# A change to a kernel

A Trainium2 kernel in raw Bass. Each change is traced through the code before it is run; then its result is given, and at the end why.

## The inputs

From the reference program:

~~~python
D_MODEL = 1024
BATCH = 1
SEQ = 256
DEPTH = 2
MIX_A = D_MODEL // 2
RET_HEADS = 4
RET_HEAD_DIM = (D_MODEL - MIX_A) // RET_HEADS
RET_WIDTH = RET_HEADS * RET_HEAD_DIM
IN_COLS = 2 * MIX_A + 4 * RET_WIDTH
CONV_WIDTH = 31
RET_CHUNK = 128
ROPE_BASE = 10000.0
S5_GROUP = 16
S5_GROUPS = D_MODEL // S5_GROUP
S5_STATE = 64
D_FF = 4 * D_MODEL
N_EVEN = (DEPTH + 1) // 2
N_ODD = DEPTH // 2
EPS = 1e-6
N_A_LAYERS = DEPTH // 2
N_B_LAYERS = DEPTH - N_A_LAYERS
SSM_EXPAND = 2
D_INNER = SSM_EXPAND * D_MODEL
SSM_HEAD_DIM = 64
SSM_HEADS = D_INNER // SSM_HEAD_DIM
SSM_GROUPS = 4
SSM_HPG = SSM_HEADS // SSM_GROUPS
D_STATE = 128
CONV_WIDTH_2 = 4
CONV_CH = D_INNER + 2 * SSM_GROUPS * D_STATE
SSM_IN = D_INNER + CONV_CH + SSM_HEADS
CHUNK = 128
ATT_HEADS = 16
KV_HEADS = 4
HEAD_DIM = 64
Q_PER_KV = ATT_HEADS // KV_HEADS
ATT_WIDTH = ATT_HEADS * HEAD_DIM
KV_WIDTH = KV_HEADS * HEAD_DIM
WINDOW = 128
BLOCK = WINDOW
ROPE_THETA = 10000.0
PLE_DIM = 256
def setup_inputs(seed=0):
    out = dict(first_inputs(seed))
    for name, value in second_inputs(seed + 1).items():
        if name != "x":
            out[name + "_2"] = value
    return out
def setup_inputs(seed=0):
    import zlib
    import numpy as np
    out = dict(_drawn_inputs(seed))
    spreads = {}
    factors = {'conv_b': 8.0,
     'cln_g': 5.84,
     'cln_b': 8.0,
     's5_lam_re': 64.0,
     'ssm_conv_b_2': 2.882,
     'kv_norm_w_2': 7.831,
     'k_norm_w_2': 8.0,
     'attn_norm_w_2': 8.0,
     'q_norm_w_2': 8.0,
     'attn_sinks_2': 64.0,
     'ple_norm_w_2': 8.0}
    for name, (base, spread) in spreads.items():
        noise = np.random.default_rng([zlib.crc32(name.encode()), seed]).standard_normal(out[name].shape)
        drawn = base * np.exp(spread * noise) if base else spread * noise
        out[name] = jnp.asarray(drawn.astype(out[name].dtype))
    for name, factor in factors.items():
        out[name] = (out[name] * factor).astype(out[name].dtype)
    return out
~~~

## The kernel

This version passes the check below. Parts that the changes do not touch are left out, as marked.

~~~python
from contextlib import ExitStack
import numpy as np
import concourse.bass as bass
from concourse import mybir
F32 = mybir.dt.float32
F32R = mybir.dt.float32r
I32 = mybir.dt.int32
ALU = mybir.AluOpType
ACT = mybir.ActivationFunctionType
AX = mybir.AxisListType
P = 128
D = 1024
DT = D // P
T = 256
# ... lines 15 to 22 left out
FT = FF // P
# ... lines 24 to 52 left out
SHIFT_M, SCALE_M, GATE_M, SHIFT_F, SCALE_F, GATE_F = range(6)
# ... lines 54 to 97 left out
STACKS = [
# ... lines 99 to 101 left out
    [("cln_g", 4), ("cln_b", 4), ("norm_f", 8), ("ssm_norm_w_2", 8), ("kv_norm_w_2", 8), ("attn_norm_w_2", 8),
     ("ple_norm_w_2", 16), ("ssm_gnorm_w_2", 16), ("c", 8), ("k_norm_w_2", 1), ("q_norm_w_2", 1)],
]
def weight_plan():
# ... lines 106 to 120 left out
    phase("ssm_out", [("ssm_out", k, n) for k in range(2) for n in range(4)])
# ... lines 122 to 126 left out
    phase("attn_out", [("attn_out", 0, n) for n in range(4)])
# ... lines 128 to 130 left out
SPLIT_LO = {"fc1_0": "vector", "glu": "vector", "fc1_1": "vector", "fc2_1": "vector", "xbc": "vector", "z": "vector",
            "ssm_out": "vector", "ple_gate_0": "vector", "q": "vector", "gate": "vector",
            "attn_out": "vector", "ple_gate_1": "vector"}
SPLIT_SETS = (("fc1_0", 8), ("glu", 4), ("fc1_1", 8), ("fc2_1", 16), ("xbc", 8), ("ssm_out", 16), ("ple_gate_0", 8), ("q", 8),
              ("attn_out", 8), ("ple_gate_1", 8))
# ... lines 136 to 150 left out
def program(nc, dram, out):
    plan, first_block = weight_plan()
# ... lines 153 to 157 left out
    with ctx:
# ... lines 159 to 166 left out
        def sem(name):
            return ctx.enter_context(nc.semaphore(name))
# ... lines 169 to 175 left out
        gains = sb("gains", [P, 4, DT])
        xT = sb("xT", [P, DT, T])
        hT = sb_both("hT", [P, DT, T])
        sq = sb_both("sq", [P, DT, T])
        rstd = sb("rstd", [P, T])
# ... lines 181 to 184 left out
        hid = big[:, :].rearrange("p (t n) -> p t n", t=FT)
# ... lines 186 to 206 left out
        def col(name, n=None):
            for s, rows in enumerate(STACKS):
                at = 0
                for row, count in rows:
                    if row == name:
                        return cols[:, s, at:at + count] if n is None else cols[:, s, at + n:at + n + 1]
                    at += count
            raise KeyError(name)
        def mod(layer, which, n=None):
# ... lines 216 to 222 stand in the diff
        s5_near = w_high_plain[:, :, :, :].rearrange("p s a b -> p s (a b)").rearrange("p s (q x) -> p s q x", q=4)
        const_here = sem("const_here")
        tables_here = sem("tables_here")
        w_high_ready = sem("w_high_ready")
        w_low_vector = sem("w_low_vector")
# ... lines 228 to 235 left out
        x_ready = sem("x_ready")
# ... lines 237 to 245 left out
        sq_ready = sem("sq_ready")
        stat_ready = sem("stat_ready")
        rstd_ready = sem("rstd_ready")
        hn_ready = sem("hn_ready")
# ... lines 250 to 337 left out
        zs_ready = sem("zs_ready")
        y_psum = sem("y_psum")
        y_skipped = sem("y_skipped")
        y_gated = sem("y_gated")
        group_sq = sem("group_sq")
        group_stat = sem("group_stat")
# ... lines 344 to 349 stand in the diff
        qk2_stat = sem("qk2_stat")
        qk2_rstd = sem("qk2_rstd")
        qk2_normed = sem("qk2_normed")
        qk2_swapped = sem("qk2_swapped")
        qk2_ready = sem("qk2_ready")
        k_both_ready = sem("k_both_ready")
# ... lines 356 to 417 left out
        h_perm = mix_flat.rearrange("p (k n) -> p k n", k=DT)
        h_rows = big[0:NCH, :].rearrange("s (g j c) -> s g j c", g=GROUPS, j=L)
        u_in = hT[:, :, :].rearrange("p a b -> p (a b)").rearrange("p (g s) -> p g s", g=GROUPS)
        state, at = carve(more, 0, 2, GROUPS, NCH)
        e_rows = [more[:, 4096 + 512 * n:4608 + 512 * n] for n in range(2)]
        turns_in = [sq[:, :, :].rearrange("p a b -> p (a b)").rearrange("p (t x) -> p t x", t=4),
# ... lines 424 to 441 left out
        ple_prod, at = carve(more, at, DT, T)
# ... lines 443 to 483 left out
        ple_gate, at = carve(ada_w_flat, at, 2, 2 * T)
# ... lines 485 to 494 left out
        ready, left, first_unit = [], [], {}
# ... lines 496 to 499 left out
        def units(phase, blocks_each, leaves):
            first_unit[phase] = len(ready)
            for n, leave in enumerate(leaves):
                ready.append(first_block.get(phase, 0) + (n + 1) * blocks_each)
                left.append(leave)
        units("w_in", 1, [(sg_ready, 1), (a_ready, 1), (sg_ready, 2), (a_ready, 2)]
              + [(qk_copied, n + 1) for n in range(4)] + [(v_ready, 1), (v_ready, 2), (g_ready, 1), (g_ready, 2)])
        units("w_out", 1, [(x_ready, n + 1) for n in range(4)])
        units("fc1_0", 1, [(hid_relu, n + 1) for n in range(16)])
        units("fc2_0", 4, [(x_ready, 4 + n + 1) for n in range(4)])
        units("s5_in", 1, [(s5_e, n + 1) for n in range(8)])
        units("s5_out", 2, [(s5_z, n + 1) for n in range(4)])
        units("glu", 1, [x for n in range(4) for x in ((glu_sig, n + 1), (glu_mul, n + 1))])
        units("fc1_1", 1, [(hid_relu, 16 + n + 1) for n in range(16)])
        units("fc2_1", 4, [(x_ready, 12 + n + 1) for n in range(4)])
        units("xbc", 1, [(xbc_copied, n + 1) for n in range(XBC_UNITS)])
        units("z", 1, [(zs_ready, n + 1) if kind == "z" else (group_rstd_ready, n + 1) for kind, n in Z_UNITS])
        for n in range(8):
            ready[first_unit["z"] + Z_UNITS.index(("z", n))] = first_block["z"] + n + 1
        units("ssm_out", 1, [(x_ready, 20 + n + 1) for n in range(4)])
        for n in range(4):
            ready[first_unit["ssm_out"] + n] += 4
        for layer, version in ((0, 7), (1, 9)):
            if layer == 1:
                units("kv", 1, [(qk2_copied, 1), (v2_ready, 1)])
                units("q", 1, [(qk2_copied, 2 + n) for n in range(4)])
                units("gate", 1, [(g2_ready, n + 1) if kind == "gate" else (o_ready, n + 1) for kind, n in ATT_UNITS])
                for n in range(4):
                    ready[first_unit["gate"] + ATT_UNITS.index(("gate", n))] = first_block["gate"] + n + 1
                units("attn_out", 1, [(x_ready, 28 + n + 1) for n in range(4)])
# ... lines 530 to 536 stand in the diff
            return PS[u % FIRST_BANKS] if u < first else PS[(u - first) % BANKS]
        def left_before(u):
            first = first_unit["s5_in"]
            if u < first:
                return left[u - FIRST_BANKS] if u >= FIRST_BANKS else None
            return left[u - BANKS] if u >= first + BANKS else None
        block = ctx.enter_context(nc.Block())
        @block.sync
        def _(sp):
            sp.dma_start(const[:, 0:FIRST], dram["const"][:, 0:FIRST]).then_inc(const_here, 16)
            sp.dma_start(cols[:, :, :], dram["cols"]).then_inc(cols_here, 16)
            sp.dma_start(xT[:, :, :], dram["x"]).then_inc(x_here, 16)
# ... lines 549 to 614 left out
        def _(act):
# ... lines 616 to 621 left out
            def round_to(end):
                while split_next[0] < len(split_order) and split_order[split_next[0]] < end:
                    c = split_next[0]
                    b = split_order[c]
                    act.wait_ge(w_here[b % RING], here[b])
                    near_read = b - first_block["glu"]
                    if near_read in (0, 1):
                        act.wait_ge(blocks_done, first_block["glu"] - 2 * (1 - near_read))
                    elif c >= 2:
                        act.wait_ge(blocks_done, split_order[c - 2] + 1)
                    for half in range(2):
                        ks = slice(4 * half, 4 * half + 4)
                        nc.scalar.activation(w_high[:, c % 2, ks], ring[:, b % RING, ks], ACT.Copy)\
                            .then_inc(w_high_ready, 1)
                    split_next[0] += 1
            def round_tiles(dst, src, bias=None):
                if bias is None:
                    ins = nc.scalar.activation(rounded(dst), src, ACT.Copy)
                else:
                    ins = nc.scalar.activation(rounded(dst), src, ACT.Identity, bias=bias, scale=1.0)
                ins.then_inc(a_high, 1)
            def round_normed(count):
                for k in range(DT):
                    act.wait_ge(hn_ready, count + k + 1)
                    round_tiles(sq[:, k], hT[:, k])
            def unit(phase, n):
                u = first_unit[phase] + n
                round_to(ready[u] + 1)
                act.wait_ge(blocks_done, ready[u])
                return pair(bank_of(u))
# ... lines 652 to 654 left out
            nc.scalar.activation(c_spread[:, :, PIECES - 1], col("c"), ACT.Silu).then_inc(c_ready, 1)
            def log_and_exp():
                nc.scalar.preload_act_table_set("natural_log_exp_and_others")
            normed_before = (0, 8, 16, 24, 32, 32, 40, 48, 64)
            def norm_squares(i, version):
                log_and_exp()
                for p in range(4):
                    if version == 0:
                        act.wait_ge(x_here, 16)
                    else:
                        act.wait_ge(x_ready, 4 * (version - 1) + p + 1)
                    if p == 0 and i > 0:
                        act.wait_ge(stat_ready, i)
                    nc.scalar.activation(squares(i)[:, 2 * p:2 * p + 2], xT[:, 2 * p:2 * p + 2], ACT.Square)\
                        .then_inc(sq_ready, 1)
            def norm_rstd(i):
                act.wait_ge(stat_ready, i + 1)
                if i > 0:
                    act.wait_ge(hn_ready, normed_before[i])
                link(nc.scalar.activation(lnv[:, :], STAT[:, 0:T], ACT.Ln, bias=eps, scale=1.0 / D))
                nc.scalar.activation(rstd[:, :], lnv[:, :], ACT.Exp, scale=-0.5).then_inc(rstd_ready, 1)
            def norm_stats(i, version):
                norm_squares(i, version)
                norm_rstd(i)
            def shift(i, layer, which):
                for k in range(DT):
                    act.wait_ge(hn_ready, 8 * i + k + 1)
                    dst, src = hT[:, k], hT[:, k]
# ... lines 683 to 685 left out
                    nc.scalar.activation(dst, src, ACT.Identity, bias=mod(layer, which, k), scale=1.0)\
# ... lines 687 to 695 left out
            norm_stats(0, 0)
# ... lines 697 to 699 left out
            for j in range(2):
                ps = unit("w_in", 2 * j)
                if j:
                    act.wait_ge(a_ready, 1)
                nc.scalar.activation(sgate, ps, ACT.Sigmoid).then_inc(sg_ready, 1)
                modulation_row(PIECES + 2 * j)
                modulation_row(PIECES + 2 * j + 1)
            for j in range(4):
                ps = unit("w_in", 4 + j)
# ... lines 709 to 712 left out
            for j in range(2):
                ps = unit("w_in", 8 + j)
                nc.scalar.activation(vnat[:, :, NB * j:NB * j + NB], ps, ACT.Copy).then_inc(v_ready, 1)
                modulation_row(PIECES + 8 + j)
            for j in range(2):
                ps = unit("w_in", 10 + j)
                nc.scalar.activation(gsilu[:, 2 * j:2 * j + 2], ps, ACT.Silu).then_inc(g_ready, 1)
                modulation_row(PIECES + 10 + j)
            log_and_exp()
            for h in range(HEADS):
                act.wait_ge(ret_psum, h + 1)
                nc.scalar.activation(ret[:, h], MISC[2][:, 0:T], ACT.Copy)
                nc.scalar.activation(ret_sq[:, h % 2], MISC[2][:, 0:T], ACT.Square).then_inc(ret_copied, 1)
# ... lines 726 to 736 left out
            nc.scalar.activation(sq[:, 0:MT], conv, ACT.Square).then_inc(cen_sq, 1)
            act.wait_ge(ln_psum, 2)
            link(nc.scalar.activation(lnv[:, :], STAT[:, 0:T], ACT.Ln, bias=eps, scale=1.0 / MIX))
            nc.scalar.activation(rstd[:, :], lnv[:, :], ACT.Exp, scale=-0.5).then_inc(ln_rstd, 1)
            act.wait_ge(s5_args, 1)
            nc.scalar.activation(s5_mag, s5_a, ACT.Exp).then_inc(s5_fun, 1)
            for k in range(MT):
                act.wait_ge(ln_scaled, k + 1)
                nc.scalar.activation(mixT[:, k], conv[:, k], ACT.Silu, bias=col("cln_b", k), scale=1.0)\
# ... lines 746 to 749 left out
            def relu_unit(phase, n):
                nc.scalar.activation(hid[:, 2 * n:2 * n + 2], unit(phase, n), ACT.Relu).then_inc(hid_relu, 1)
            def square_unit(n):
                act.wait_ge(hid_relu, n + 1)
                a = hid[:, 2 * n:2 * n + 2]
                nc.scalar.activation(a, a, ACT.Square).then_inc(hid_ready, 1)
# ... lines 756 to 772 left out
            for p in range(4):
                modulation_row(24 + p)
                if p == 2:
                    round_to(first_block["fc1_0"] + 2)
            norm_stats(1, 1)
            for k in range(DT):
                act.wait_ge(hn_ready, 8 * 1 + k + 1)
                round_tiles(sq[:, k], hT[:, k], mod(0, SHIFT_F, k))
# ... lines 781 to 808 left out
            nc.scalar.activation(shrink[:, :, 1:NCH], s5_a.unsqueeze(2).to_broadcast([P, GROUPS, NCH - 1]), ACT.Exp,
# ... lines 810 to 812 left out
            norm_stats(2, 2)
# ... lines 814 to 821 left out
            def copy_e(n):
                act.wait_ge(blocks_done, ready[first_unit["s5_in"] + n])
# ... lines 824 to 827 left out
            for n in range(8):
                if n < 7:
                    copy_e(n + 1)
                ps = bank_of(first_unit["s5_in"] + n)
# ... lines 832 to 836 left out
            def copy_states(n):
                act.wait_ge(turned_out, n + 1)
                if n >= 2:
                    act.wait_ge(blocks_done, ready[first_unit["s5_out"] + n - 2])
# ... lines 841 to 845 left out
            def gelu(n):
                act.wait_ge(blocks_done, ready[first_unit["s5_out"] + n])
                dst = z_cols[:, n // 2, :, 64 * (n % 2):64 * (n % 2) + 64].rearrange("p j (a c) -> p a j c", c=GC)
                src = bank_of(first_unit["s5_out"] + n)[:, :].rearrange("p (a j c) -> p a j c", a=4, j=L)
                nc.scalar.activation(dst, src, ACT.Gelu_apprx_tanh).then_inc(s5_z, 1)
            def round_z(half):
                for n in (2 * half, 2 * half + 1):
                    act.wait_ge(z_ready, 2 * half + 2)
                    round_tiles(sq[:, 2 * n:2 * n + 2], mixT[:, 2 * n:2 * n + 2])
# ... lines 855 to 861 left out
            round_to(first_block["glu"] + 1)
# ... lines 863 to 867 left out
            for n in range(4):
                ps = unit("glu", 2 * n)
                if n:
                    act.wait_ge(glu_mul, n)
                nc.scalar.activation(glu_gate, ps, ACT.Sigmoid).then_inc(glu_sig, 1)
            round_to(first_block["fc1_1"] + 1)
            norm_stats(3, 3)
            for k in range(DT):
                act.wait_ge(hn_ready, 8 * 3 + k + 1)
                round_tiles(sq[:, k], hT[:, k], mod(1, SHIFT_F, k))
            for n in range(17):
                if n < 16:
                    relu_unit("fc1_1", n)
                if n >= 1:
                    act.wait_ge(hid_ready, 16 + n)
                    round_tiles(hid_high[:, 2 * n - 2:2 * n], hid[:, 2 * n - 2:2 * n])
            round_to(first_block["xbc"] + 1)
            act.wait_ge(small_here, 16)
            nc.scalar.activation(rounded(dt_w_high), dt_w, ACT.Copy).then_inc(dt_w_rounded, 1)
            norm_stats(4, 4)
# ... lines 888 to 890 left out
            norm_stats(5, 5)
            round_normed(32)
            act.wait_ge(pad_zero, 1)
            for m in range(XBC_UNITS):
                ps = unit("xbc", m)
# ... lines 896 to 900 left out
                for i in range(2):
                    tile = 16 + 2 * m + i if m < 4 else 2 * (m - 4) + i
                    ins = nc.scalar.activation(convolved[:, m % 2, T * i:T * i + T], ps[:, i], ACT.Copy,
                                               scale=col("ssm_conv_w_2", 72 + tile))
# ... lines 905 to 910 left out
                def silu(m):
                    act.wait_ge(xbc_conv, m + 1)
                    for i in range(2):
                        tile = 16 + 2 * m + i if m < 4 else 2 * (m - 4) + i
                        dst = bc_tiles[:, 2 * m + i] if m < 4 else xs[:, tile]
                        ins = nc.scalar.activation(dst, convolved[:, m % 2, T * i:T * i + T], ACT.Silu,
                                                   bias=col("ssm_conv_b_2", tile), scale=1.0)
# ... lines 918 to 921 left out
            log_and_exp()
# ... lines 923 to 925 left out
            def group_squared(g):
# ... lines 927 to 929 left out
                nc.scalar.activation(group_squares[:, 4 * (g % 2):4 * (g % 2) + 4], xs[:, 4 * g:4 * g + 4], ACT.Square)\
                    .then_inc(group_sq, 1)
            def group_root(g):
# ... lines 933 to 935 left out
                ps = bank_of(first_unit["z"] + Z_UNITS.index(("group", g)))
# ... lines 937 to 939 left out
            def round_group(g):
                for t in range(4 * g, 4 * g + 4):
                    act.wait_ge(y_ready, t + 1)
                    round_tiles(y_high[:, t], xs[:, t])
            decays(0)
            decays(1)
            for n in range(8):
                ps = unit("z", Z_UNITS.index(("z", n)))
                nc.scalar.activation(zs[:, 2 * n:2 * n + 2], ps, ACT.Silu).then_inc(zs_ready, 1)
                log_and_exp()
# ... lines 950 to 954 left out
                if n == 6:
                    round_to(first_block["ssm_out"] + 1)
# ... lines 957 to 960 left out
            round_to(first_block["ssm_out"] + 2)
            group_squared(3)
            group_root(2)
            round_to(first_block["ssm_out"] + 3)
            round_group(2)
            group_root(3)
# ... lines 967 to 985 stand in the diff
            round_normed(56)
            def head_norm(m):
                ps = unit("kv", 0) if m == 0 else unit("q", m - 1)
                if m >= 2:
                    act.wait_ge(qk2_stat, m - 1)
                nc.scalar.activation(head_sq2[:, 2 * (m % 2):2 * (m % 2) + 2], ps, ACT.Square)
                nc.scalar.activation(qk2[:, 2 * m:2 * m + 2], ps, ACT.Copy).then_inc(qk2_copied, 1)
                if m == 0:
                    ps = unit("kv", 1)
# ... lines 995 to 1026 left out
            def round_output(t):
                act.wait_ge(o_ready, t + 1)
                round_tiles(att_high[:, t], mixT[:, t])
            def gate_silu(n):
                nc.scalar.activation(g2[:, 2 * n:2 * n + 2], unit("gate", ATT_UNITS.index(("gate", n))), ACT.Silu)\
                    .then_inc(g2_ready, 1)
                log_and_exp()
# ... lines 1034 to 1037 left out
                    gate_silu((t + 1) // 2)
                if t + 1 < ATT_TILES:
                    exponents(t + 1)
                copy_turned(t)
                if t >= 2:
                    round_output(t - 2)
            round_to(first_block["attn_out"] + 2)
            round_output(ATT_TILES - 2)
            round_output(ATT_TILES - 1)
            embedding(1, 8, 8)
            for n in range(4):
                act.wait_ge(x_psum, n + 1)
                nc.scalar.activation(out_rows[:, :, NB * n:NB * n + NB], pair(bank_of(first_unit["final"] + n)),
                                     ACT.Copy).then_inc(out_copied, 1)
        @block.tensor
        def _(pe):
            def start_unit(phase, n):
                u = first_unit[phase] + n
                if left_before(u):
# ... lines 1057 to 1091 left out
            def project(phase, n, x, arrived=None, unit=None):
                ps = pair(start_unit(phase, n if unit is None else unit))
# ... lines 1094 to 1114 left out
            def swept(phase, n, unit=None):
                b = first_block[phase] + n
                ps = pair(start_unit(phase, n if unit is None else unit))
                high, low = w_high[:, split_place[b] % 2], rounded(ring[:, b % RING])
                x_high, x_low = rounded(sq[:, :, :]), rounded(hT[:, :, :])
# ... lines 1120 to 1165 left out
                if n < ADA_PIECES:
                    turn, slot = divmod(n - PIECES, ADA_SLOTS)
                    pe.wait_ge(ada_here[slot], 16 * (turn + 1))
                    last = partial_rows(piece, ada_slots[slot])
                last.then_inc(ada_parts, 1)
# ... lines 1171 to 1177 stand in the diff
                for k in range(DT):
                    if k % 2 == 0:
# ... lines 1180 to 1186 stand in the diff
            pe.wait_ge(c_ready, 1)
            for n in range(PIECES):
                pe.wait_ge(ada0_here[n // 2], 32)
                w = (big, more)[n // 4][:, 2048 * (n % 4):2048 * (n % 4) + 2048]
                last = partial_rows(n, w.rearrange("p (k n) -> p k n", k=KB))
# ... lines 1192 to 1197 left out
            for n in range(8):
                project("w_in", n, (hT,), h_arrived(0) if n == 0 else None)
                modulation(PIECES + n)
            for n in range(8, 10):
                project_tokens("w_in", n, hT)
                modulation(PIECES + n)
            for n in range(10, 12):
                project("w_in", n, (hT,))
                modulation(PIECES + n)
            pe.wait_ge(mods_ready, 1)
            pe.wait_ge(rstd_ready, 1)
# ... lines 1209 to 1244 left out
            for k in range(MT):
                last = nc.tensor.matmul(STAT[:, 0:T], ones, sq[:, k], start=(k == 0), stop=(k == MT - 1))
# ... lines 1247 to 1255 left out
            norm_stats(1)
# ... lines 1257 to 1288 left out
            for n in range(16):
                if n == 0:
                    swept("fc1_0", 0)
                else:
                    project("fc1_0", n, (sq, hT))
# ... lines 1294 to 1308 left out
            for n in range(4):
                project_deep("fc2_0", n, 4, (hid,), lambda k: pe.wait_ge(hid_ready, k // 2 + 1) if k % 2 == 0 else None,
                             after_block)
            norm_stats(2)
# ... lines 1313 to 1402 left out
            for n in range(8):
                project("glu", n, (sq, mixT), split_arrived("glu", 2) if n == 0 else None)
            norm_stats(3)
            for n in range(16):
                if n == 0:
                    swept("fc1_1", 0)
                else:
                    project("fc1_1", n, (sq, hT))
            for n in range(4):
                project_deep("fc2_1", n, 4, (hid_high, hid), split_arrived("fc2_1", 2))
            norm_stats(4)
            norm_stats(5)
# ... lines 1415 to 1422 left out
            def spread(t):
                if t >= 2:
                    pe.wait_ge(seg_ready, t - 1)
                for h in range(2):
                    one_hot = ident[0:SSM_HEADS, 2 * t + h:2 * t + h + 1].to_broadcast([SSM_HEADS, P])
# ... lines 1428 to 1450 left out
            for m in range(XBC_UNITS):
                if m == 0:
                    swept("xbc", 0)
                else:
                    project("xbc", m, (sq, hT))
                if m == 0:
                    pe.wait_ge(small_here, 16)
                    pe.wait_ge(dt_w_low, 1)
                    for i in range(TT):
                        for k in range(KB):
                            for n, (x, w) in enumerate(((sq, dt_w_high), (hT, dt_w_high), (sq, dt_w))):
# ... lines 1462 to 1490 left out
            for n in range(8):
                project("z", n, (sq, hT), unit=Z_UNITS.index(("z", n)))
# ... lines 1493 to 1503 left out
            for kb in range(2):
                for n in range(4):
                    if kb == 0:
                        banks.append(pair(start_unit("ssm_out", n)))
                    arrived = split_arrived("ssm_out") if n == 0 else None
                    block_products("ssm_out", 4 * kb + n, (lambda k: arrived(KB * kb + k)) if arrived else None,
# ... lines 1510 to 1514 left out
            def embedding(layer, norm):
                w = start_block(f"ple_proj_{layer}", 0).rearrange("p a b -> p (a b)").rearrange(
                    "p (k n) -> p k n", k=PLE // P)
                pe.wait_ge(p_here, 16)
                for n in range(4):
                    ps = pair(start_unit(f"ple_proj_{layer}", n))
                    for i in range(2):
                        for k in range(PLE // P):
# ... lines 1523 to 1532 stand in the diff
            norm_stats(7)
            def head_stats(m):
                pe.wait_ge(qk2_copied, m + 1)
                if m >= 2:
                    pe.wait_ge(qk2_rstd, m - 1)
# ... lines 1538 to 1574 left out
            project("kv", 0, (mixT,), lambda k: pe.wait_ge(hn_ready, 48 + k + 1))
            project_tokens("kv", 1, mixT)
            head_stats(0)
            for n in range(4):
                if n == 0:
                    swept("q", 0)
                else:
                    project("q", n, (sq, hT))
# ... lines 1583 to 1585 left out
            def gate(n):
                project("gate", n, (sq, hT), unit=ATT_UNITS.index(("gate", n)))
# ... lines 1588 to 1598 left out
            for n in range(4):
                project("attn_out", n, (att_high, mixT), split_arrived("attn_out") if n == 0 else None)
            embedding(1, 8)
            for n in range(4):
                ps = pair(start_unit("final", n))
                pe.wait_ge(x_ready, 4 * 8 + n + 1)
                for t in range(TT):
                    for i in range(2):
                        last = nc.tensor.transpose(ps[:, t, P * i:P * i + P], xT[:, 2 * n + i, P * t:P * t + P], ident)
                last.then_inc(x_psum, 1)
        @block.vector
        def _(dve):
# ... lines 1611 to 1620 left out
            def lower_to(end):
                while split_next[0] < len(split_order) and split_order[split_next[0]] < end:
                    c = split_next[0]
                    b = split_order[c]
                    for half in range(2):
                        dve.wait_ge(w_high_ready, 2 * c + half + 1)
                        ks = slice(4 * half, 4 * half + 4)
                        w = ring[:, b % RING, ks]
                        nc.vector.tensor_tensor(rounded(w), w, w_high[:, c % 2, ks], ALU.subtract)\
                            .then_inc(w_low_vector, 1)
                    split_next[0] += 1
            def lower_tiles(name, n, full, high):
                dve.wait_ge(a_high, SET_BASE[name] + n + 1)
                nc.vector.tensor_tensor(rounded(full), full, rounded(high), ALU.subtract).then_inc(a_low, 1)
            def unit(phase, n):
                u = first_unit[phase] + n
                lower_to(ready[u] + 1)
                dve.wait_ge(blocks_done, ready[u])
                return pair(bank_of(u))
            dve.wait_ge(const_here, 16)
            dve.wait_ge(cols_here, 16)
            def modulation(g):
# ... lines 1643 to 1649 left out
                nc.vector.tensor_tensor(mods[:, g * n:g * n + n], src, col("ada_b")[:, g * n:g * n + n],
                                        ALU.add).then_inc(mods_ready, 1)
            def gain(i):
                layer, which = i // 2, (SCALE_M, SCALE_F)[i % 2]
                dve.wait_ge(mods_ready, 3 * layer + (1, 3)[i % 2])
                link(nc.vector.scalar_tensor_tensor(out=gains[:, i], in0=mod(layer, which), scalar=1.0,
                                                    in1=col("norm_g")[:, 8 * i:8 * i + 8], op0=ALU.add, op1=ALU.mult))
            def normed(i, gain_col):
                dve.wait_ge(rstd_ready, i + 1)
                for k in range(DT):
                    nc.vector.scalar_tensor_tensor(out=hT[:, k], in0=xT[:, k], scalar=gain_col(k), in1=rstd[:, :],
                                                   op0=ALU.mult, op1=ALU.mult).then_inc(hn_ready, 1)
            def residual(phase, gate, first=0, last=4):
                for n in range(first, last):
                    ps = unit(phase, n)
                    for i in range(2):
                        k = 2 * n + i
                        ins = nc.vector.scalar_tensor_tensor(out=xT[:, k], in0=ps[:, i], scalar=gate(k), in1=xT[:, k],
                                                             op0=ALU.mult, op1=ALU.add)
                    ins.then_inc(x_ready, 1)
# ... lines 1670 to 1674 left out
            for j in range(2):
                dve.wait_ge(sg_ready, j + 1)
                ps = unit("w_in", 2 * j + 1)
                nc.vector.tensor_tensor(apad[:, 2 * j:2 * j + 2, PAD:PAD + T], ps, sgate, ALU.mult).then_inc(a_ready, 1)
            dve.wait_ge(a_ready, 2)
            def taps(first, last):
                for tap in range(first, last):
                    for k in range(MT):
                        w = col("conv_w", 4 * tap + k)
                        if tap == 0:
                            step(nc.vector.tensor_scalar(conv[:, k], apad[:, k, 0:T], w, col("conv_b", k),
# ... lines 1686 to 1695 left out
            def rotate(j):
                dve.wait_ge(qk_copied, j + 1)
                a, b = qk[:, 2 * j:2 * j + 2], qk_swap[:, 2 * j:2 * j + 2]
                nc.vector.tensor_tensor(a, a, table("rope_cos").unsqueeze(1).to_broadcast([P, 2, T]), ALU.mult)
                link(nc.vector.tensor_tensor(b, b, table("rope_sin").unsqueeze(1).to_broadcast([P, 2, T]), ALU.mult))
# ... lines 1701 to 1728 left out
            nc.vector.tensor_tensor(conv, conv, mean.to_broadcast([P, MT, T]), ALU.subtract).then_inc(centred, 1)
# ... lines 1730 to 1736 left out
            def lower_next():
                lower_to(split_order[split_next[0]] + 1)
# ... lines 1739 to 1791 left out
            def s5_inputs_scaled(between):
                dve.wait_ge(braw_here, 16)
                shape = [P, GROUPS, GC]
                f = tuple(x.unsqueeze(2).to_broadcast(shape) for x in (s5_fr, s5_fi))
# ... lines 1796 to 1864 left out
            dve.wait_ge(rstd_ready, 2)
            for k in range(DT):
                nc.vector.scalar_tensor_tensor(out=hT[:, k], in0=xT[:, k], scalar=gains[:, 1, k:k + 1],
                                               in1=rstd[:, :], op0=ALU.mult, op1=ALU.mult).then_inc(hn_ready, 1)
            for k in range(DT):
                dve.wait_ge(a_high, SET_BASE["fc1_0"] + k + 1)
                nc.vector.scalar_tensor_tensor(out=rounded(hT[:, k]), in0=hT[:, k], scalar=mod(0, SHIFT_F, k),
                                               in1=rounded(sq[:, k]), op0=ALU.add, op1=ALU.subtract).then_inc(a_low, 1)
# ... lines 1873 to 1968 left out
            lower_to(first_block["glu"] + 1)
            for n in range(2):
                lower_tiles("glu", n, mixT[:, 2 * n:2 * n + 2], sq[:, 2 * n:2 * n + 2])
            dve.wait_ge(z_psum, 3)
            nc.vector.tensor_copy(z_tiles(1, 0), z_turned(0)).then_inc(z_ready, 1)
            for n in range(2, 4):
                lower_tiles("glu", n, mixT[:, 2 * n:2 * n + 2], sq[:, 2 * n:2 * n + 2])
            for n in range(4):
                lower_to(first_block["glu"] + 2 * n + 2)
                dve.wait_ge(glu_sig, n + 1)
                ps = unit("glu", 2 * n + 1)
                if n >= 1:
                    dve.wait_ge(x_ready, 8 + n)
                tt(glu_prod, ps, glu_gate, ALU.mult).then_inc(glu_mul, 1)
                dve.wait_ge(glu_mul, n + 1)
                for i in range(2):
                    k = 2 * n + i
                    ins = nc.vector.scalar_tensor_tensor(out=xT[:, k], in0=glu_prod[:, i], scalar=mod(1, GATE_M, k),
                                                         in1=xT[:, k], op0=ALU.mult, op1=ALU.add)
                ins.then_inc(x_ready, 1)
            dve.wait_ge(rstd_ready, 4)
            for k in range(DT):
                nc.vector.scalar_tensor_tensor(out=hT[:, k], in0=xT[:, k], scalar=gains[:, 3, k:k + 1],
                                               in1=rstd[:, :], op0=ALU.mult, op1=ALU.mult).then_inc(hn_ready, 1)
            for k in range(DT):
                dve.wait_ge(a_high, SET_BASE["fc1_1"] + k + 1)
                nc.vector.scalar_tensor_tensor(out=rounded(hT[:, k]), in0=hT[:, k], scalar=mod(1, SHIFT_F, k),
                                               in1=rounded(sq[:, k]), op0=ALU.add, op1=ALU.subtract).then_inc(a_low, 1)
            def square_unit(base, n):
                dve.wait_ge(hid_relu, base + n + 1)
                a = hid[:, 2 * n:2 * n + 2]
                nc.vector.tensor_tensor(a, a, a, ALU.mult).then_inc(hid_ready, 1)
            for n in range(17):
                if n < 16:
                    lower_to(first_block["fc1_1"] + n + 2)
                    square_unit(16, n)
                if n >= 1:
                    lower_tiles("fc2_1", n - 1, hid[:, 2 * n - 2:2 * n], hid_high[:, 2 * n - 2:2 * n])
# ... lines 2007 to 2012 left out
            dve.wait_ge(rstd_ready, 5)
            for k in range(DT):
                ins = nc.vector.scalar_tensor_tensor(out=xT[:, k], in0=xT[:, k], scalar=col("norm_f", k), in1=rstd[:, :],
                                                     op0=ALU.mult, op1=ALU.mult)
                if k % 2:
                    ins.then_inc(x_ready, 1)
# ... lines 2019 to 2022 left out
            def plain_norm(i, name, dst, first=0):
                dve.wait_ge(rstd_ready, i + 1)
                for k in range(DT):
                    nc.vector.scalar_tensor_tensor(out=dst[:, k], in0=xT[:, k], scalar=col(name, first + k),
                                                   in1=rstd[:, :], op0=ALU.mult, op1=ALU.mult).then_inc(hn_ready, 1)
            def split_norm(i, name, phase, first=0, before_low=None):
                dve.wait_ge(rstd_ready, i + 1)
                for k in range(DT):
                    nc.vector.scalar_tensor_tensor(out=hT[:, k], in0=xT[:, k], scalar=col(name, first + k),
                                                   in1=rstd[:, :], op0=ALU.mult, op1=ALU.mult).then_inc(hn_ready, 1)
                for k in range(DT):
                    lower_tiles(phase, k, hT[:, k], sq[:, k])
# ... lines 2035 to 2037 left out
            lower_to(first_block["xbc"] + 1)
            split_norm(5, "ssm_norm_w_2", "xbc")
            def convolve(m):
                dve.wait_ge(xbc_copied, m + 1)
                src = padded[:, m % 4].rearrange("p (k n) -> p k n", k=2)
                for tap in range(3):
                    for i in range(2):
                        tile = 16 + 2 * m + i if m < 4 else 2 * (m - 4) + i
                        w = col("ssm_conv_w_2", 24 * tap + tile)
# ... lines 2047 to 2072 left out
            def weigh_by_dt(n):
                dve.wait_ge(xt_psum, n + 1)
                ps = (STAT, MISC[2])[n % 2][:, :].rearrange("p (k t h c) -> p k t h c", k=2, t=TT, h=2)
                for i in range(2):
                    tile = 2 * n + i
                    ins = nc.vector.tensor_tensor(
                        xdt[:, :, P * tile:P * tile + P].rearrange("p t (h c) -> p t h c", h=2), ps[:, i],
                        dt_y[:, :, 2 * tile:2 * tile + 2].unsqueeze(3).to_broadcast([P, TT, 2, SSM_DIM]), ALU.mult)
# ... lines 2081 to 2091 left out
            lower_to(first_block["xbc"] + 2)
            for m in range(XBC_UNITS):
                if m == 0:
# ... lines 2095 to 2097 left out
                    link(nc.vector.tensor_tensor(dt_y, ps, dt_bias.unsqueeze(1).to_broadcast([P, TT, SSM_HEADS]), ALU.add))
                    link(nc.vector.tensor_scalar(dt_p, dt_y, -1.0, None, ALU.mult))
                    nc.vector.tensor_tensor(dt_s, dt_y, dt_p, ALU.max).then_inc(dt_args, 1)
                lower_to(first_block["xbc"] + m + 2)
                convolve(m)
                if m == 0:
                    lower_to(first_block["xbc"] + 3)
# ... lines 2105 to 2117 left out
            def group_normed(g):
                dve.wait_ge(group_rstd_ready, g + 1)
                for t in range(4 * g, 4 * g + 4):
                    nc.vector.scalar_tensor_tensor(out=xs[:, t], in0=xs[:, t], scalar=col("ssm_gnorm_w_2", t),
                                                   in1=group_rstd[:, g % 2], op0=ALU.mult, op1=ALU.mult)\
                        .then_inc(y_ready, 1)
            def weigh(t):
                dve.wait_ge(seg_exp, t + 1)
                s = seg[:, t % 2]
                nc.vector.tensor_tensor(s, s, cb[:, t // 4].unsqueeze(1).to_broadcast([P, 2, SEG]), ALU.mult)\
# ... lines 2128 to 2130 left out
            lower_to(first_block["z"] + 1)
# ... lines 2132 to 2136 left out
            def lower_group(g):
                for t in range(4 * g, 4 * g + 4):
                    lower_tiles("ssm_out", t, xs[:, t], y_high[:, t])
            for n in range(8):
                lower_to(first_block["z"] + n + 2)
# ... lines 2142 to 2159 left out
                if n == 5:
                    lower_group(0)
            lower_to(first_block["ssm_out"] + 2)
            group_normed(2)
            lower_to(first_block["ssm_out"] + 3)
            lower_group(2)
# ... lines 2166 to 2189 stand in the diff
            def head_normed(m):
                dve.wait_ge(qk2_rstd, m + 1)
                for i in range(2):
                    a = qk2[:, 2 * m + i]
                    ins = nc.vector.scalar_tensor_tensor(out=a, in0=a, scalar=col("q_norm_w_2" if m else "k_norm_w_2", 0),
                                                         in1=head_rstd2[:, m % 2, T * i:T * i + T], op0=ALU.mult,
                                                         op1=ALU.mult)
                ins.then_inc(qk2_normed, 1)
            def rotate2(m):
                dve.wait_ge(qk2_swapped, m + 1)
                a, b = qk2[:, 2 * m:2 * m + 2], swap2[:, m % 2].rearrange("p (k n) -> p k n", k=2)
                nc.vector.tensor_tensor(a, a, rope_cos.unsqueeze(1).to_broadcast([P, 2, T]), ALU.mult)
                link(nc.vector.tensor_tensor(b, b, rope_sin.unsqueeze(1).to_broadcast([P, 2, T]), ALU.mult))
                nc.vector.tensor_tensor(a, a, b, ALU.add).then_inc(qk2_ready, 1)
            def masked(t):
# ... lines 2205 to 2217 left out
                sink = sinks[:, 2 * t:2 * t + 2].unsqueeze(2).to_broadcast([P, 2, 2])
# ... lines 2219 to 2233 left out
            def gated_output(t):
                dve.wait_ge(o_psum, t + 1)
                dve.wait_ge(g2_ready, t // 2 + 1)
                nc.vector.tensor_tensor(mixT[:, t],
                                        bank_of(first_unit["gate"] + ATT_UNITS.index(("out", t)))[:, 0:T], g2[:, t], ALU.mult).then_inc(o_ready, 1)
            for m in range(5):
                lower_to(first_block["q"] + m + 1)
# ... lines 2241 to 2246 left out
            lower_to(first_block["gate"] + 2)
            for t in range(ATT_TILES):
                if t in (1, 3):
                    lower_to(first_block["gate"] + (t + 1) // 2 + 2)
# ... lines 2251 to 2254 left out
                    rotate2(4)
                if t >= 1:
                    gated_output(t - 1)
                if t >= 4:
                    lower_tiles("attn_out", t - 4, mixT[:, t - 4], att_high[:, t - 4])
            lower_to(first_block["attn_out"] + 1)
# ... lines 2261 to 2268 stand in the diff
    "w_fc2", "norm_f", "p_2", "positions_2", "ssm_norm_w_2", "ssm_in_w_2", "ssm_conv_w_2", "ssm_conv_b_2",
    "ssm_dt_bias_2", "ssm_a_log_2", "ssm_d_2", "ssm_gnorm_w_2", "ssm_out_w_2", "kv_norm_w_2", "kv_w_2",
    "k_norm_w_2", "attn_norm_w_2", "attn_in_w_2", "q_norm_w_2", "attn_sinks_2", "attn_out_w_2", "ple_norm_w_2",
    "ple_gate_w_2", "ple_proj_w_2",
]
def weights_by_name(inputs):
    w = {"w_in": inputs["w_in"][0], "w_out": inputs["w_out"][0], "glu_a": inputs["w_glu_a"][0][Z_ORDER],
         "glu_b": inputs["w_glu_b"][0][Z_ORDER], "ssm_in": inputs["ssm_in_w_2"][0], "ssm_out": inputs["ssm_out_w_2"][0],
         "kv": inputs["kv_w_2"], "attn_in": inputs["attn_in_w_2"][0], "attn_out": inputs["attn_out_w_2"][0]}
    for layer in range(2):
        w[f"fc1_{layer}"], w[f"fc2_{layer}"] = inputs["w_fc1"][layer], inputs["w_fc2"][layer]
        w[f"ple_gate_{layer}"], w[f"ple_proj_{layer}"] = inputs["ple_gate_w_2"][layer], inputs["ple_proj_w_2"][layer]
# ... lines 2281 to 2283 left out
def laid_out_inputs(inputs):
# ... lines 2285 to 2311 left out
    return {
# ... lines 2313 to 2317 left out
        "x": by_partition(x["x"][0].T).reshape(P, DT, T),
# ... lines 2319 to 2342 left out
~~~

## The check

Each version is built for the chip and then run in the instruction-level simulator with its race detector on. The run must end, and the outputs must be finite and agree with the reference within bounds. A version can fail by a data race, a semaphore race, a deadlock, NaN or inf, wrong values, a read of memory that it has not written, or a refusal by the build. The simulator fills memory that was never written with NaN and refuses most reads of bytes that still belong to an earlier tile. The race detector takes semaphore waits and drains, with what follows from them, as order. Queue order serves between TensorE's matmuls and transposes, except in the row-tile case below; on another engine it does not order a compute instruction's write after an earlier compute instruction's read, whatever the distance. It also counts as data races, when nothing orders them, two engines on one PSUM bank and 32-partition quadrant, reads included; two matmuls from different row tiles of one tiling mode into one bank and quadrant; and two Pool instructions in which different Q7 cores both read or both write the same 16 partitions, the cores being counted from each operand's start partition. A wait on an engine's compute instruction covers its earlier compute instructions. Most reads of SBUF or PSUM bytes last written under another tensor's name are refused, padding included.

## Change 1, to the kernel above

~~~diff
--- before.py
+++ after.py
@@ -216,7 +216,7 @@
             at = layer * 48 + which * 8
             return mods[:, at:at + 8] if n is None else mods[:, at + n:at + n + 1]
         def squares(i):
-            return hid[:, 0:DT] if i in (3, 7) else sq
+            return hid[:, 0:DT] if i in (3, 6, 7, 8) else sq
         def rounded(x):
             return bass.AP(tensor=twins[x.tensor.name], offset=x.offset, ap=x.ap)
         w_high = rounded(w_high_plain[:, :, :, :])
@@ -344,6 +344,7 @@
         group_rstd_ready = sem("group_rstd_ready")
         y_ready = sem("y_ready")
         pp_ready = sem("pp_ready")
+        ple_scaled = sem("ple_scaled")
         ple_sig = sem("ple_sig")
         ple_mul = sem("ple_mul")
         qk2_copied = sem("qk2_copied")
@@ -530,7 +531,7 @@
             units(f"ple_proj_{layer}", 0, [(pp_ready, 4 * layer + n + 1) for n in range(4)])
             for n in range(4):
                 ready[first_unit[f"ple_proj_{layer}"] + n] = first_block[f"ple_proj_{layer}"] + 1
-            units(f"ple_gate_{layer}", 1, [(ple_sig, 4 * layer + n + 1) for n in range(4)])
+            units(f"ple_gate_{layer}", 1, [(ple_scaled, 4 * layer + n + 1) for n in range(4)])
         units("final", 0, [(out_copied, n + 1) for n in range(4)])
         def bank_of(u):
             first = first_unit["s5_in"]
@@ -967,19 +968,28 @@
             round_to(first_block["ssm_out"] + 4)
             round_group(3)
             def embedding(layer, norm, version):
-                round_to(first_block[f"ple_gate_{layer}"] + 1)
-                norm_squares(norm, version)
+                log_and_exp()
+                for n in range(4):
+                    if n == 3:
+                        round_to(first_block[f"ple_gate_{layer}"] + 1)
+                    act.wait_ge(x_ready, 4 * (version - 1) + n + 1)
+                    for k in (2 * n, 2 * n + 1):
+                        act.wait_ge(hn_ready, normed_before[norm] + k + 1)
+                        round_tiles(sq[:, k], hT[:, k])
+                    if n == 0:
+                        act.wait_ge(stat_ready, norm)
+                    nc.scalar.activation(squares(norm)[:, 2 * n:2 * n + 2], xT[:, 2 * n:2 * n + 2], ACT.Square)\
+                        .then_inc(sq_ready, 1)
                 for n in range(4):
                     ps = unit(f"ple_proj_{layer}", n)
                     nc.scalar.activation(ple_prod[:, 2 * n:2 * n + 2], ps, ACT.Copy).then_inc(pp_ready, 1)
+                round_to(first_block[f"ple_gate_{layer}"] + 2)
                 norm_rstd(norm)
-                round_normed(normed_before[norm])
                 for n in range(4):
-                    ps = unit(f"ple_gate_{layer}", n)
-                    if n >= 2:
-                        act.wait_ge(ple_mul, 4 * layer + n - 1)
-                    nc.scalar.activation(ple_gate[:, n % 2].rearrange("p (k n) -> p k n", k=2), ps, ACT.Sigmoid)\
-                        .then_inc(ple_sig, 1)
+                    round_to(first_block[f"ple_gate_{layer}"] + min(n + 3, 4))
+                    act.wait_ge(ple_scaled, 4 * layer + n + 1)
+                    g = ple_gate[:, n % 2]
+                    nc.scalar.activation(g, g, ACT.Sigmoid).then_inc(ple_sig, 1)
             embedding(0, 6, 6)
             round_to(first_block["q"] + 1)
             norm_stats(7, 7)
@@ -1171,7 +1181,7 @@
             def idle_products(i, count):
                 for _ in range(count):
                     nc.tensor.matmul(MISC[2 if i == 5 else 0][:, 0:T], ident, const[:, 0:T], start=True, stop=True)
-            def norm_stats(i):
+            def norm_stats(i, idle=True):
                 if i > 0:
                     pe.wait_ge(rstd_ready, i)
                 idle_products(i, {1: 4, 5: 5, 7: 8}.get(i, 0))
@@ -1180,7 +1190,7 @@
                         pe.wait_ge(sq_ready, 4 * i + k // 2 + 1)
                     last = nc.tensor.matmul(STAT[:, 0:T], ones, squares(i)[:, k], start=(k == 0), stop=(k == DT - 1))
                 last.then_inc(stat_ready, 1)
-                if i > 0:
+                if i > 0 and idle:
                     idle_products(i, 5)
             pe.wait_ge(const_here, 16)
             norm_stats(0)
@@ -1523,10 +1533,10 @@
                             last = nc.tensor.matmul(ps[:, i], w[:, k, P * (2 * n + i):P * (2 * n + i) + P],
                                                     p_tiles[:, 2 * layer + k], start=(k == 0), stop=(k == PLE // P - 1))
                 last.then_inc(blocks_done, 1)
-                norm_stats(norm)
                 for n in range(4):
                     if n == 0:
                         swept(f"ple_gate_{layer}", 0)
+                        norm_stats(norm, idle=False)
                     else:
                         project(f"ple_gate_{layer}", n, (sq, hT))
             embedding(0, 6)
@@ -2166,24 +2176,33 @@
             group_normed(3)
             lower_to(first_block["ssm_out"] + 4)
             lower_group(3)
-            def add_projection(phase):
+            def embedding(layer, norm, phase, version):
                 for n in range(4):
                     nc.vector.tensor_tensor(xT[:, 2 * n:2 * n + 2], xT[:, 2 * n:2 * n + 2], unit(phase, n), ALU.add)\
                         .then_inc(x_ready, 1)
-            add_projection("ssm_out")
-            def embedding(layer, norm):
-                lower_to(first_block[f"ple_gate_{layer}"] + 1)
-                split_norm(norm, "ple_norm_w_2", f"ple_gate_{layer}", 8 * layer)
+                    dve.wait_ge(x_ready, 4 * (version - 1) + n + 1)
+                    for k in (2 * n, 2 * n + 1):
+                        nc.vector.tensor_scalar(hT[:, k], xT[:, k], col("ple_norm_w_2", 8 * layer + k), None, ALU.mult)\
+                            .then_inc(hn_ready, 1)
+                    for k in (2 * n - 2, 2 * n - 1) if n else ():
+                        lower_tiles(f"ple_gate_{layer}", k, hT[:, k], sq[:, k])
+                for k in (6, 7):
+                    lower_tiles(f"ple_gate_{layer}", k, hT[:, k], sq[:, k])
+                lower_to(first_block[f"ple_gate_{layer}"] + 2)
+                dve.wait_ge(rstd_ready, norm + 1)
                 for n in range(4):
-                    lower_to(first_block[f"ple_gate_{layer}"] + min(n + 2, 4))
+                    g = ple_gate[:, n % 2].rearrange("p (k n) -> p k n", k=2)
+                    if n >= 2:
+                        dve.wait_ge(ple_mul, 4 * layer + n - 1)
+                    nc.vector.tensor_tensor(g, unit(f"ple_gate_{layer}", n), rstd[:, :].unsqueeze(1).to_broadcast([P, 2, T]),
+                                            ALU.mult).then_inc(ple_scaled, 1)
                     dve.wait_ge(ple_sig, 4 * layer + n + 1)
-                    g = ple_gate[:, n % 2].rearrange("p (k n) -> p k n", k=2)
                     a = ple_prod[:, 2 * n:2 * n + 2]
                     nc.vector.tensor_tensor(a, a, g, ALU.mult).then_inc(ple_mul, 1)
                     dve.wait_ge(ple_mul, 4 * layer + n + 1)
                     nc.vector.tensor_tensor(xT[:, 2 * n:2 * n + 2], xT[:, 2 * n:2 * n + 2], a, ALU.add)\
                         .then_inc(x_ready, 1)
-            embedding(0, 6)
+            embedding(0, 6, "ssm_out", 6)
             lower_to(first_block["q"] + 1)
             plain_norm(7, "kv_norm_w_2", mixT)
             split_norm(7, "attn_norm_w_2", "q")
@@ -2261,8 +2280,7 @@
             gated_output(ATT_TILES - 1)
             for t in range(4, ATT_TILES):
                 lower_tiles("attn_out", t, mixT[:, t], att_high[:, t])
-            add_projection("attn_out")
-            embedding(1, 8)
+            embedding(1, 8, "attn_out", 8)
 INPUTS = [
     "x", "c", "norm_g", "ada_w", "ada_b", "w_in", "conv_w", "conv_b", "cln_g", "cln_b", "w_out", "s5_lam_re",
     "s5_lam_im", "s5_log_step", "s5_b_re", "s5_b_im", "s5_c_re", "s5_c_im", "s5_d", "w_glu_a", "w_glu_b", "w_fc1",
~~~

### Trace

1. The diff, hunk by hunk.
 - `squares(i)`: norms 6 and 8 now write squares into `hid[:, 0:DT]`, not `sq`.
 - New semaphore `ple_scaled`.
 - The `ple_gate` PSUM units are now released by `ple_scaled`, not `ple_sig`.
 - ScalarE `embedding`: the opening `round_to(first_block[ple_gate]+1)` moves into the loop at `n == 3`. Rounding of `hT` into `sq` and the squares interleave there. The sigmoid runs in place on `ple_gate`.
 - TensorE `norm_stats` gains `idle`, and the embedding calls it after `swept(ple_gate, 0)`.
 - VectorE `embedding` merges `add_projection`, scales by the norm weight only, lowers tiles, and multiplies the gate's PSUM by `rstd`.
 - The tail call becomes `embedding(1, 8, "attn_out", 8)`.

2. Semaphore totals of the new x/hn loop. `ssm_out` units carry `(x_ready, 20 + n + 1)`, so 21..24. Version 6 waits `4 * 5 + n + 1` = 21..24, which matches. For layer 1, `28 + n + 1` = 29..32 against `4 * 7 + n + 1` = 29..32, which also matches. `hn_ready`: `normed_before[6]` = 40 and eight increments give 48; `normed_before[8]` = 64 gives 72. These counts agree.

3. Does `rstd` of norm 6 get overwritten by norm 7 while VectorE still reads it? `norm_rstd(7)` waits `hn_ready` 48, which is now reached before the `rstd` read. However, ScalarE has waited `ple_scaled` 4 in `act.wait_ge(ple_scaled, 4 * layer + n + 1)`, and that increment sits on the instruction reading `rstd`. It closes there.

4. The gate buffer. `ple_gate[:, n % 2]` is written by VectorE at n and n+2. The n = 2 write waits `ple_mul` 1, whose instruction read slot 0 after `ple_sig` 1. ScalarE reads it after `ple_scaled`. The PSUM operand goes to VectorE with one PSUM input and one SBUF input, which is legal by the Trainium skill's PSUM page (at most one PSUM tensor input). The bank is released by its reader, `ple_scaled`. Ordered.

5. `hT` and `sq`. VectorE writes `hT[0]` after `x_ready` 21, hence after `ssm_out` blocks that follow every `z` product; ScalarE's `sq` write follows `hn_ready` 41. The lowering of tiles 2n-2 and 2n-1 waits `a_high`, posted by `round_tiles` after its read of `hT`. Closed. Whether `hid[:, 0:DT]`, the front of `big`, is free during `ssm_out` and `attn_out` depends on carving lines left out.

6. What went with the removed opening `round_to`? On ScalarE the printed order before the function is `round_to(first_block["ssm_out"] + 4)`, `round_group(3)`, then `embedding(0, 6, 6)`. Let F be the first `ssm_out` block. The phase is `for k in range(2) for n in range(4)`, so it has blocks F..F+7. After `round_to(F + 4)` only F..F+3 are rounded. `round_group` calls only `round_tiles`, which rounds no weights.
 Previously `round_to(first_block["ple_gate_0"] + 1)` came first in `embedding` and carried F+4..F+7 along with the first gate block.

7. Running the new ScalarE loop at n = 0: `log_and_exp()`, then `if n == 3` is false, so nothing is rounded. Next is `act.wait_ge(x_ready, 4 * 5 + 1)`, that is 21. Who posts 21? VectorE's `tensor_tensor(xT..., unit("ssm_out", 0), ALU.add)`. Its `unit` runs `lower_to(ready[u] + 1)`; `ready` is F+0+1, plus 4 from `ready[first_unit["ssm_out"] + n] += 4`, so F+5. The call is `lower_to(F + 6)`, covering F+4 and F+5.
 For F+4 it executes `dve.wait_ge(w_high_ready, 2 * c + half + 1)`. Only ScalarE's `round_to` posts those, two per split block, and it stopped after F+3. VectorE therefore waits for the rounding of F+4, while ScalarE waits for `x_ready` 21, which stands behind that VectorE wait.

8. Can F+4 be outside `split_order`? The construction of `split_order` is left out. `SPLIT_LO` names `ssm_out` by phase, without a block restriction, and `SPLIT_SETS` gives it 16 activation tiles, the full width of both k halves. Even with respect to TensorE alone, `blocks_done` F+5 needs block F+4, and `block_products("ssm_out", 4 * kb + n, ...)` uses the same path for kb = 1. Nothing printed exempts the second half.

9. Could another ScalarE call round F+4 earlier? The lines from `round_to(first_block["ssm_out"] + 4)` to the `x_ready` wait are all printed. The earlier calls end at +1, +2 and +3. `log_and_exp` only preloads a table set. No `unit(...)` on ScalarE precedes the wait inside the function; `unit("ple_proj_0", 0)` comes after the loop. The cycle stays open.

10. The same place in layer 1. ScalarE has done `round_to(first_block["attn_out"] + 2)`, so blocks A and A+1. VectorE's unit 0 does `lower_to(A + 2)`, which passes, and `x_ready` 29 follows. Unit 1 does `lower_to(A + 3)`, needing block A+2, while ScalarE at n = 1 waits `x_ready` 30. Its `round_to` stands at n = 3, so a second cycle of the same shape lies there, later than the first.

11. The TensorE move: `swept(ple_gate, 0)` before `norm_stats` needs `sq`, the lowered `hT` and block 0 of the gate. ScalarE supplies the last at n = 3, and `norm_rstd` comes after it. No cycle of its own here, but it is not reached.

12. Weighing. The cycle of step 7 involves only in-order queues and fixed semaphore counts, so every schedule meets it, at the first trip of the first embedding. The possible overlap in `big` from step 5 rests on unseen lines and could be met at most after `x_ready` 21. The forecast is a hang: ScalarE on `x_ready` 21, VectorE on `w_high_ready` for the fifth `ssm_out` block, and TensorE behind them.

Verdict before the run: it deadlocks (chance of passing: 6 in 100).

### Result

The version deadlocked.

~~~text
DeadlockException: Deadlock detected!
simulate(): machine quiescent with 25 timeline(s) still parked — deadlock:
  core 0 I-12394: parked on SemWait { wait: SyncWait { sync_type: semaphore, id: 102, ant_name: Some("w_high_ready"), wait_mode: sem_ge_imm, wait_value: Some(161), wait_reg: None }, receive_overhead_ns: 7 }
  core 0 I-1727: parked on SemWait { wait: SyncWait { sync_type: semaphore, id: 118, ant_name: Some("x_ready"), wait_mode: sem_ge_imm, wait_value: Some(21), wait_reg: None }, receive_overhead_ns: 4 }
  core 0 I-376: parked on SemWait { wait: SyncWait { sync_type: semaphore, id: 115, ant_name: Some("blocks_done"), wait_mode: sem_ge_imm, wait_value: Some(129), wait_reg: None }, receive_overhead_ns: 0 }
[cut]
~~~

## Trying a fix

Steps 6, 7 and 10 found it: VectorE's `w_high_ready` 161 is `2 * 80 + 0 + 1`, split block 80's first half; ScalarE holds that rounding behind `x_ready` 21. Each trip, in both layers, must round what VectorE's `unit` lowers before its `x_ready` wait.

~~~diff
--- before.py
+++ after.py
@@ -971,4 +971,5 @@
                 log_and_exp()
                 for n in range(4):
+                    round_to(ready[first_unit[("ssm_out", "attn_out")[layer]] + n] + 1)
                     if n == 3:
                         round_to(first_block[f"ple_gate_{layer}"] + 1)
~~~

ScalarE now rounds to the same `ready + 1` bound that VectorE's `unit` lowers to, in both layers. Each new rounding waits only for the block two split places back, already lowered by an earlier trip, so no new cycle appears. The increment totals stay the same. The main risk was hidden by the hang: `hid[:, 0:DT]` may overlap data in `big` that `ssm_out` or `attn_out` still reads. A pass is more likely. Chance of passing: 80 in 100.

The patched version passed the check.

The pass confirms that the cycle is gone; the patched version was not run on a chip. The patch cures the fault and keeps the change. Two claims in the forecast are wrong: `act.wait_ge(w_here[b % RING], here[b])` is a second wait, on weight loads whose lines are left out, so that they close no new cycle rests on the pass; and for F+4, F+5 and A+2 the blocks two places back were lowered before the loop. Nor must each trip round: layer 1's n = 0 adds nothing. The layer 1 cure was not tested alone.

## Why change 1 failed

The rule comes from the code's in-order queues: ScalarE must have issued the rounding that VectorE's `unit` needs before it waits for that unit's result. The removed opening `round_to` supplied this ahead of the squares. The waits are in the program itself, and the Trainium skill's page on debugging hangs lists unsatisfiable semaphore waits as a cause, so a chip would hang too.

The trace in hindsight. The trace's forecast was right, and steps 6, 7 and 10 hold. Step 8 leaned on the left-out `split_order`. The parked value settles that the fifth `ssm_out` block is split: fc1_0, glu, fc1_1, fc2_1, xbc and z give 16+8+16+16+12+8 = 76 earlier split blocks, so F+4 is c = 80. Step 10's second cycle was not reached in the failing run. The patched version does not have it, since its first three trips in layer 1 round to A+2, A+3 and A+4. Step 5 left open whether the front of `big` is free; the patched version leaves that choice as it was, and its pass settles it for the simulator only.

To carry over. When a change moves or interleaves a call that prepares weights for another engine, list every block that its range covered and check that each is still prepared before the first wait for an increment that the other engine posts only after using that block, even where the result itself is not computed from it. A producer must not wait for an increment that its consumer can post only after increments which the producer issues later.
